# Closing output projection after attention: PSUM pools of the first token tile and order of its last products

A Trainium2 kernel in Tile, reviewed for correctness before it was run.

## The reference

~~~python
import math
import jax, jax.numpy as jnp
from jax import lax
import numpy as np
D_MODEL = 1024
BATCH = 1
SEQ = 512
DEPTH = 2
N_A = DEPTH // 2
N_B = DEPTH - N_A
CONV_W = 3
HEAD_DIM = 64
N_HEADS = D_MODEL // HEAD_DIM
N_KV_HEADS = 4
GROUP = N_HEADS // N_KV_HEADS
WINDOW = 128
BLOCK = 128
ROT_DIM = HEAD_DIM // 4
ROPE_THETA = 500000.0
D_FF = ((8 * D_MODEL // 3 + 255) // 256) * 256
EPS = 1e-6
NEG = -1e30
kernel_name = "yoco_shortconv_swa_sink_hybrid"
def rmsnorm(x, g):
    xf = x.astype(jnp.float32)
    r = lax.rsqrt(jnp.mean(xf * xf, axis=-1, keepdims=True) + EPS)
    return (xf * r).astype(x.dtype) * g
def rope_tables(seq_len, dtype):
    inv_freq = ROPE_THETA ** (-jnp.arange(0, ROT_DIM, 2, dtype=jnp.float32) / ROT_DIM)
    ang = jnp.arange(seq_len, dtype=jnp.float32)[:, None] * inv_freq[None, :]
    return jnp.cos(ang)[:, None, :].astype(dtype), jnp.sin(ang)[:, None, :].astype(dtype)
def partial_rotary(t, cos, sin):
    half = ROT_DIM // 2
    t1, t2, rest = t[..., :half], t[..., half:ROT_DIM], t[..., ROT_DIM:]
    return jnp.concatenate([t1 * cos - t2 * sin, t2 * cos + t1 * sin, rest], axis=-1)
def causal_depthwise_conv3(u, w):
    s = u.shape[1]
    up = jnp.pad(u, ((0, 0), (CONV_W - 1, 0), (0, 0)))
    return up[:, 0:s] * w[0] + up[:, 1:s + 1] * w[1] + up[:, 2:s + 2] * w[2]
def short_conv_mixer(h, w_in, conv_w, w_out):
    bcx = h @ w_in
    b_gate, c_gate, u = jnp.split(bcx, 3, axis=-1)
    y = b_gate * causal_depthwise_conv3(c_gate * u, conv_w)
    return y @ w_out
def swiglu(h, w_gate_up, w_down):
    g, u = jnp.split(h @ w_gate_up, 2, axis=-1)
    return (jax.nn.silu(g) * u) @ w_down
def sliding_window_sink_attention(q, k, v, sinks):
    bsz, s = q.shape[0], q.shape[1]
    nb = s // BLOCK
    qb = q.reshape(bsz, nb, BLOCK, N_KV_HEADS, GROUP, HEAD_DIM)
    def with_prev(t):
        tb = t.reshape(bsz, nb, BLOCK, N_KV_HEADS, HEAD_DIM)
        prev = jnp.concatenate([jnp.zeros_like(tb[:, :1]), tb[:, :-1]], axis=1)
        return jnp.concatenate([prev, tb], axis=2)
    kk, vv = with_prev(k), with_prev(v)
    scale = 1.0 / math.sqrt(HEAD_DIM)
    scores = jnp.einsum('bnqhgd,bnkhd->bnhgqk', qb, kk).astype(jnp.float32) * scale
    qi = jnp.arange(BLOCK)[:, None]
    kj = jnp.arange(2 * BLOCK)[None, :]
    diff = BLOCK + qi - kj
    band = (diff >= 0) & (diff < WINDOW)
    not_pad = (jnp.arange(nb)[:, None, None] > 0) | (kj[None] >= BLOCK)
    valid = band[None] & not_pad
    scores = jnp.where(valid[None, :, None, None], scores, NEG)
    sink = jnp.broadcast_to(
        sinks.astype(jnp.float32).reshape(N_KV_HEADS, GROUP)[None, None, :, :, None, None],
        scores.shape[:-1] + (1,))
    probs = jax.nn.softmax(jnp.concatenate([scores, sink], axis=-1), axis=-1)[..., :-1]
    out = jnp.einsum('bnhgqk,bnkhd->bnqhgd', probs.astype(v.dtype), vv)
    return out.reshape(bsz, s, N_HEADS * HEAD_DIM)
def setup_inputs(seed: int = 0) -> dict:
    key = jax.random.key(seed)
    ks = jax.random.split(key, 24)
    f32 = jnp.float32
    D, F = D_MODEL, D_FF
    QD = N_HEADS * HEAD_DIM
    KVD = N_KV_HEADS * HEAD_DIM
    def nrm(k, shape, fan_in):
        return jax.random.normal(k, shape, f32) * (fan_in ** -0.5)
    def gain(k, shape):
        return 1.0 + 0.05 * jax.random.normal(k, shape, f32)
    return {
        "x": jax.random.normal(ks[0], (BATCH, SEQ, D), f32),
        "a_pre_norm": gain(ks[1], (N_A, D)),
        "a_w_in": nrm(ks[2], (N_A, D, 3 * D), D),
        "a_conv_w": nrm(ks[3], (N_A, CONV_W, D), CONV_W),
        "a_w_out": nrm(ks[4], (N_A, D, D), D),
        "a_post_norm": gain(ks[5], (N_A, D)),
        "ffn_pre_norm": gain(ks[6], (DEPTH, D)),
        "ffn_w_gate_up": nrm(ks[7], (DEPTH, D, 2 * F), D),
        "ffn_w_down": nrm(ks[8], (DEPTH, F, D), F),
        "ffn_post_norm": gain(ks[9], (DEPTH, D)),
        "kv_norm": gain(ks[10], (D,)),
        "w_kv": nrm(ks[11], (D, 2 * KVD), D),
        "b_pre_norm": gain(ks[12], (N_B, D)),
        "b_w_q": nrm(ks[13], (N_B, D, QD), D),
        "b_sinks": 0.5 * jax.random.normal(ks[14], (N_B, N_HEADS), f32),
        "b_w_o": nrm(ks[15], (N_B, QD, D), QD),
        "b_post_norm": gain(ks[16], (N_B, D)),
    }
def reference(x, a_pre_norm, a_w_in, a_conv_w, a_w_out, a_post_norm,
              ffn_pre_norm, ffn_w_gate_up, ffn_w_down, ffn_post_norm,
              kv_norm, w_kv,
              b_pre_norm, b_w_q, b_sinks, b_w_o, b_post_norm):
    bsz, s, _ = x.shape
    cos, sin = rope_tables(s, x.dtype)
    h = x
    for l in range(DEPTH):
        if l < N_A:
            mix = short_conv_mixer(rmsnorm(h, a_pre_norm[l]), a_w_in[l], a_conv_w[l], a_w_out[l])
            h = h + rmsnorm(mix, a_post_norm[l])
        else:
            j = l - N_A
            if j == 0:
                kv = rmsnorm(h, kv_norm) @ w_kv
                k_sh, v_sh = jnp.split(kv, 2, axis=-1)
                k_sh = partial_rotary(k_sh.reshape(bsz, s, N_KV_HEADS, HEAD_DIM), cos, sin)
                v_sh = v_sh.reshape(bsz, s, N_KV_HEADS, HEAD_DIM)
            q = (rmsnorm(h, b_pre_norm[j]) @ b_w_q[j]).reshape(bsz, s, N_HEADS, HEAD_DIM)
            q = partial_rotary(q, cos, sin)
            attn = sliding_window_sink_attention(q, k_sh, v_sh, b_sinks[j]) @ b_w_o[j]
            h = h + rmsnorm(attn, b_post_norm[j])
        ff = swiglu(rmsnorm(h, ffn_pre_norm[l]), ffn_w_gate_up[l], ffn_w_down[l])
        h = h + rmsnorm(ff, ffn_post_norm[l])
    return h
_drawn_inputs = setup_inputs
def setup_inputs(seed=0):
    import zlib
    import numpy as np
    out = dict(_drawn_inputs(seed))
    spreads = {}
    factors = {'b_sinks': 5.944}
    for name, (base, spread) in spreads.items():
        noise = np.random.default_rng([zlib.crc32(name.encode()), seed]).standard_normal(out[name].shape)
        drawn = base * np.exp(spread * noise) if base else spread * noise
        out[name] = __import__('jax').numpy.asarray(drawn.astype(out[name].dtype))
    for name, factor in factors.items():
        out[name] = (out[name] * factor).astype(out[name].dtype)
    return out
~~~

## The kernel before

This version passed the check below.

Parts that the change does not touch are left out, as marked.

~~~python
from contextlib import ExitStack
import numpy as np
import concourse.bass as bass
import concourse.tile as tile
from concourse import mybir
from concourse._compat import with_exitstack
from concourse.masks import make_identity
F32 = mybir.dt.float32
F32R = mybir.dt.float32r
AF = mybir.ActivationFunctionType
ALU = mybir.AluOpType
PSUM = bass.MemoryType.PSUM
P = 128
D = 1024
S = 512
KT = D // P
F = 2816
NF = F // P
ROUNDS = [(0, 6), (6, 10), (10, 14), (14, 18), (18, 22)]
PLAIN = 2
OPENED = 2
ADDED = (1, 2, 3, 4, 5, 7)
BEGIN = {
# ... lines 24 to 28 left out
CONV = (
    "b2 b3 X1 X2 X6 X5 X7 X3 X4 b4 Y1 Y2 Y6 b5 Y5 Y7 Y3 Y4 c6 P1 P5 P6 P3 u6 P7 P2 P4 b6 w0 c7 u7 w1 b7 w2 w3"
)
CROSS = (2, 6)
LAST = (9, 6, 4, 2)
WARM = 9
LEAD = 2
LINE_LEAD = 3
FIVE = 3
EARLY_IN, REST_IN = 2, 0
ORDER = (
    "R- S0 T0 T1 O- Q0 M0 Q1 Z0 P0 P1 S1 T2 T3 L0 Q2 L1 G M1 E00 E01 k H- g0 Q3 P2 P3 B E10 E11 Z1 z0 W0 L2 L3 A A A N0 W1 W2 N1 W3 g1 z1"
)
ORDER_LATE = (
    "T0 S0 R- g0 M0 T1 G O- P0 Z0 S1 P1 T2 H- g1 T3 L0 L1 W0 E00 P2 E01 M1 P3 L2 Z1 E10 E11 L3 z0 N0 N1 b W1 o- z1 W2 W3"
)
ORDER_LAST = ORDER.replace(" O-", "").replace("L1 G", "L1 O- l y o- G")
NEXT = (0, 1, 2, 3, 4)
STEP = {
# ... lines 48 to 51 left out
N_SLOT, N_WIDE, N_RAW, N_W = 35, 18, 7, 4
BOTH = 4
EARLY = 4
HD = 64
PAIRED = 4
REST = {5: 0, 7: 2, 8: 3}
NH = 16
NKV = 4
NB = 4
EPS = 1e-6
G_APRE, G_KV, G_BPRE = 0, 8, 16
G_FPRE = (24, 32)
G_CONV = 40
N_GAIN = 64
B_CONV, B_ATT, B_FFN = 0, 1, (2, 3)
# ... lines 67 to 88 left out
):
    nc = tc.nc
    E = mybir.EngineType
    ALL = {E.PE, E.DVE, E.Activation, E.Pool}
    const = ctx.enter_context(tc.tile_pool(name="const", bufs=1))
    big = ctx.enter_context(tc.tile_pool(name="big", bufs=N_SLOT))
    wides = ctx.enter_context(tc.tile_pool(name="wides", bufs=N_WIDE))
    wraw = ctx.enter_context(tc.tile_pool(name="wraw", bufs=N_RAW))
    wsp = ctx.enter_context(tc.tile_pool(name="wsp", bufs=N_W))
    small = ctx.enter_context(tc.tile_pool(name="small", bufs=3))
    hbm = ctx.enter_context(tc.tile_pool(name="hbm", bufs=1, space=bass.MemoryType.DRAM))
    ps_mm = ctx.enter_context(tc.tile_pool(name="ps_mm", bufs=4, space=PSUM))
    ps_sc = ctx.enter_context(tc.tile_pool(name="ps_sc", bufs=2, space=PSUM))
    ps_pt = ctx.enter_context(tc.tile_pool(name="ps_pt", bufs=2, space=PSUM))
# ... lines 103 to 106 left out
    def slot(s, dt=F32, w=S):
        return big.tile([P, w], dt, tag="slot", name=name(s), padded_shape=[P, S])
    def wide(s, dt=F32):
        return wides.tile([P, D], dt, tag="wide", name=name(s))
# ... lines 111 to 114 left out
    def bank(s, pool=None):
# ... lines 116 to 118 left out
        return pool.tile([P, S], F32, tag="bank", name=name(s))
    gt = const.tile([P, N_GAIN], F32, name="gt")
    ident = const.tile([P, P], F32, name="ident")
    make_identity(nc, ident)
    ones = const.tile([P, P], F32, name="ones")
    nc.vector.memset(ones, 1.0)
    ones_r = const.tile([P, P], F32R, name="ones_r")
    nc.vector.memset(ones_r.bitcast(F32), 1.0)
    mhalf = const.tile([P, 4], F32, name="mhalf")
    nc.vector.memset(mhalf, -0.5)
    mask = const.tile([P, 2 * P], F32, name="mask")
    snk = const.tile([P, NH], F32, name="snk")
    nsnk = const.tile([P, NH], F32, name="nsnk")
    hs = [None] * NB
    kept = [hbm.tile([P, D], F32, name=f"kept{t}") for t in range(NB)]
    def g(col, k):
        return gt[:, col + k : col + k + 1]
    def fetch(src, n=D):
        raw = wraw.tile([P, D], F32, tag="raw", name=name("raw"))
# ... lines 138 to 148 left out
    def split_weights(src, raw=None, slots=False, eng=nc.vector, held=None):
# ... lines 150 to 164 left out
        hi = wsp.tile([P, D], F32R, tag="whi", name=name("whi"))
        lo = wsp.tile([P, D], F32R, tag="wlo", name=name("wlo"))
        nc.scalar.activation(hi, raw, AF.Copy)
        nc.vector.tensor_tensor(out=lo, in0=raw, in1=hi.bitcast(F32), op=ALU.subtract)
        return hi, lo
    def mm3(out, whi, wlo, xhi, xlo, start, stop, **kw):
        nc.tensor.matmul(out, whi, xlo, start=start, stop=False, **kw)
        nc.tensor.matmul(out, whi, xhi, start=False, stop=False, **kw)
        nc.tensor.matmul(out, wlo, xhi, start=False, stop=stop, **kw)
    def project(ps, w, x, c0=0, c1=S):
        whi, wlo = w
        for k in range(KT):
            kk = slice(k * P, (k + 1) * P)
            mm3(ps[:, c0:c1], whi[:, kk], wlo[:, kk], x[k][0][:, c0:c1], x[k][1][:, c0:c1],
                k == 0, k == KT - 1)
    def unit(ps, t, ws, x, ks, n, k0=0, c0=0, c1=S):
        tk = slice(t * P, (t + 1) * P)
        for k in ks:
# ... lines 183 to 188 left out
    first = [wraw.tile([P, D], F32, tag="raw", name=name("raw")) for _ in range(3)]
# ... lines 190 to 209 left out
    class Update:
        def __init__(self, mix, gain, gpres):
            self.mix, self.gpres, self.gain = mix, gpres, gain
            self.s, self.v, self.r = (
                small.tile([P, n], F32, tag=tag, name=name(tag))
# ... lines 215 to 294 left out
        def split(self, n, f, hf):
# ... lines 296 to 308 left out
            )
        def keep(self, b, hf, vector=False):
            for i in range(2):
                if (i, hf, b // 2) not in self.parts:
# ... lines 313 to 348 left out
    class Ahead:
# ... lines 350 to 352 left out
        def fetch(self, n):
            for _ in range(n):
                if self.srcs:
                    self.raws.append(fetch(self.srcs.pop(0)))
        def slots(self):
            self.ready.append(split_weights(None, self.raws.pop(0), True))
            self.fetch(1)
        def hi(self):
            raw = self.raws.pop(0)
            hi = wsp.tile([P, D], F32R, tag="whi", name=name("whi"))
            lo = wsp.tile([P, D], F32R, tag="wlo", name=name("wlo"))
            nc.scalar.activation(hi, raw, AF.Copy)
            self.begun = raw, hi, lo
        def lo(self):
            raw, hi, lo = self.begun
            nc.vector.tensor_tensor(out=lo, in0=raw, in1=hi.bitcast(F32), op=ALU.subtract)
            self.ready.append((hi, lo))
            self.fetch(1)
        def one(self):
            self.hi()
            self.lo()
    class Raw:
# ... lines 375 to 378 left out
        def fetch(self, behind=False):
            self.tile, c = wraw.tile([P, D], F32, tag="raw", name=name("raw")), 0
            for src, n in zip(self.srcs, self.widths):
                dst = self.tile[:, c : c + n]
                if len(src.shape) == 3:
# ... lines 384 to 389 left out
    class Job:
        alone = slots = False
        begun = None
        def __init__(self, raws, run, then=None, make=None):
            self.raws, self.run, self.then, self.make = raws, run, then, make
        def add(self):
            if callable(self.make):
                self.make()
            elif self.make:
                raw = self.raws[0].tile
                nc.vector.tensor_tensor(out=raw, in0=raw, in1=self.raws[1].tile, op=ALU.add)
        def prepare(self):
# ... lines 402 to 405 left out
            if self.slots:
                self.w = split_weights(None, raw, True)
                return
            hi = wsp.tile([P, D], F32R, tag="whi", name=name("whi"))
            lo = wsp.tile([P, D], F32R, tag="wlo", name=name("wlo"))
            self.begun = nc.scalar.activation(hi[:, :n], raw, AF.Copy)
            nc.vector.tensor_tensor(out=lo[:, :n], in0=raw, in1=hi[:, :n].bitcast(F32),
                                    op=ALU.subtract)
            self.w = hi, lo
    def in_line(jobs, late, paced=True):
        raws = []
        for j, job in enumerate(jobs):
            for raw in job.raws:
                if raw not in raws:
                    raws.append(raw)
                raw.last = j
        n = [0]
# ... lines 423 to 433 left out
        for j, job in enumerate(jobs):
            if job.run:
                job.run(job)
            prepare(j + LINE_LEAD)
            if not paced and j + LINE_LEAD < len(jobs) and jobs[j + LINE_LEAD].begun is not None:
                pace[0] = jobs[j + LINE_LEAD].begun
            if paced and j + LINE_LEAD < len(jobs):
                issue(1 + len(issues) // 6, jobs[j + LINE_LEAD].begun)
            for _ in range(1 if paced or len(late) < 6 else 2):
                if late and not job.alone:
                    late.pop(0)()
            late += job.then() or [] if job.then else []
    class Sums:
        def __init__(self, blocks, shape, every=True):
            self.blocks = blocks
            n = 4 if every else 2
            self.sums = [hbm.tile(shape, F32, name=name("hsum")) for _ in range(n)]
# ... lines 451 to 460 left out
    def issue(n, behind=None):
        for dst, src, op in issues[:n]:
# ... lines 463 to 469 left out
            if behind is not None:
                tc.add_manual_dep(
# ... lines 472 to 485 left out
    def sum_on(at, behind=None):
        issue(len(issues), behind)
        if at in BEGIN:
            summing.append(sums_of[BEGIN[at]])
        for x in summing:
            x.step()
        summing[:] = [x for x in summing if x.steps]
    def pair_sums(gr, to):
# ... lines 494 to 500 left out
        t = [(e[:, :256], e[:, 256:])]
        to.append(t)
        def first():
            nc.scalar.activation(h, a11, AF.Copy)
# ... lines 505 to 509 left out
        def split(src):
            hi, lo = slot("ahi", F32R), slot("alo", F32R)
            nc.scalar.activation(hi, src, AF.Copy)
            nc.vector.tensor_tensor(out=lo, in0=src, in1=hi.bitcast(F32), op=ALU.subtract)
            t.append((hi, lo))
        parts = [first, lambda: add(s1, s2, a22, a21, a11), lambda: add(s3, s4, a11, a21, a12)]
        return parts + [lambda src=src: split(src) for src in (*sums, gr[:, S:])]
# ... lines 517 to 521 left out
    def seven(acts, n, mix, first):
        banks, left_of = {}, {p: n for p in range(1, 8)}
        chain = {1: "X", 6: "X", 7: "X", 4: "X", 5: "Z", 3: "Z", 2: "Y"}
        pools = {"X": ps_mm, "Y": ps_pt, "Z": ps_sc}
        into = {1: (0, 0), 2: (0, 0), 6: (0, 1), 3: (0, 1), 5: (1, 1), 7: (1, 1), 4: (1, 0)}
        begun = set()
        def product(p, ks, hi, lo):
            bs = chain[p]
            opened = bs not in banks
            if opened:
                banks[bs] = [bank("p" + bs.lower(), pools[bs]) for _ in range(2)]
            for n, k in enumerate(ks):
                kk = slice(n * S, (n + 1) * S)
                left_of[p] -= 1
                for r in range(2):
                    ah, al = left(acts[k], p, r)
                    mm3(banks[bs][r], ah, al, hi[:, kk], lo[:, kk], opened and n == 0,
                        left_of[p] == 0 and p in (4, 3, 2), skip_group_check=True)
            if left_of[p]:
                return
            i, half = into[p]
            for r in range(2):
# ... lines 544 to 546 left out
                m = mix[t][:, half * S : (half + 1) * S]
                if first and (t, half) not in begun:
                    begun.add((t, half))
                    nc.scalar.activation(m, banks[bs][r], AF.Copy, scale=1.0 - 2 * half)
                else:
# ... lines 552 to 557 left out
    epsv = small.tile([P, 4], F32, tag="epsv", name=name("epsv"))
    cols = small.tile([P, 4], F32, tag="cols", name=name("cols"))
    ws = [[wsp.tile([P, D], F32R, tag=tag, name=name(tag)) for tag in ("whi", "wlo")]
          for _ in range(3)]
    begun = [[bank("pcub", ps_mm if 3 * f + i < 4 else ps_sc) for i in range(3)]
             for f in range(2)]
    sums = small.tile([P, 8], F32, tag="sums", name=name("sums"))
# ... lines 565 to 584 left out
    SUMMED = {5: (0, 0, 1.0), 7: (0, 1, 1.0), 6: (1, 1, -1.0), 4: (1, 0, -1.0)}
# ... lines 586 to 608 left out
    warm = small.tile([P, 1], F32, tag="warm", name=name("warm"))
    nc.scalar.activation(warm, ones[:, 0:1], AF.Copy)
    idle = bank("idle", ps_pt)
    for _ in range(WARM):
        nc.tensor.matmul(idle[:, :P], ones, ones, start=True, stop=True)
    def first_hi(i, c0, c1):
        nc.scalar.activation(ws[i][0][:, c0:c1], first[i][:, c0:c1], AF.Copy)
    def first_lo(i, c0, c1):
        nc.vector.tensor_tensor(out=ws[i][1][:, c0:c1], in0=first[i][:, c0:c1],
                                in1=ws[i][0][:, c0:c1].bitcast(F32), op=ALU.subtract)
    def token_hi(k):
        nc.scalar.activation(xs[k][0], xt[k], AF.Copy, scale=g(G_APRE, k))
# ... lines 621 to 625 left out
    FIRST = {0: [(0, 0, P), (0, P, 384)], 1: [(0, 384, 768)], 2: [(0, 768, D), (1, 0, S)],
             4: [(1, S, D)], 5: [(2, 0, S)], 6: [(2, S, D)]}
    for k in range(KT):
# ... lines 629 to 639 left out
        for n in range(9):
            i, t = (n % 3, n // 3) if k == 0 else (n // 3, n % 3)
            n = 3 * k + t
            whi, wlo = (w[:, n % KT * P : (n % KT + 1) * P] for w in ws[n // KT])
            nc.tensor.matmul(begun[0][t], (whi, wlo, whi)[i], xs[k][i == 2],
                             start=k == i == 0, stop=k == KT - 1 and i == 2)
    later += [fetch(w_in[1, t]) for t in range(len(later), 3)]
# ... lines 647 to 651 left out
    tc.keep_in_program_order(nc.sync.dma_start(snk, sinks.partition_broadcast(P)))
    ws = [split_weights(None, raw, True) for raw in later[:2]]
    for k in range(4):
        scaled(k)
    square(0)
    square(1)
    for k in range(2):
        combine(k)
    ws.append(split_weights(None, later[2], True))
    square(2)
    for p in SUMMED:
        sum_hi(p, 0)
    square(3)
    for k in range(2, 4):
        combine(k)
    project(begun[1][0], ws[0], xs)
    v = small.tile([P, 4], F32, tag="v", name=name("v"))
    nc.vector.scalar_tensor_tensor(out=v, in0=sums[:, :4], scalar=EPS, in1=sums[:, 4:],
# ... lines 670 to 675 left out
    sum_lo(7, 0)
    project(begun[1][1], ws[1], xs)
    dg, dhi, dlo = slot("dg"), slot("dhi", F32R), slot("dlo", F32R)
    for b in range(NB):
# ... lines 680 to 688 left out
    res = Update(mix_c, B_CONV, [G_FPRE[0]])
    res.leaves = True
    res.eps = [epsv[:, t : t + 1] for t in range(NB)]
    def conv(f, gr=None, br=None):
# ... lines 693 to 696 left out
        if f < KT // 2:
            if f % 2 == 0:
                both.append(wide("yy"))
            y = both[-1][:, f % 2 * S : (f % 2 + 1) * S]
        else:
# ... lines 702 to 722 left out
        def split():
            hi, lo = slot("yhi", F32R), slot("ylo", F32R)
            nc.scalar.activation(hi, y, AF.Copy)
            nc.vector.tensor_tensor(out=lo, in0=y, in1=hi.bitcast(F32), op=ALU.subtract)
            ys.append((hi, lo))
        def end():
            if f >= KT // 2:
# ... lines 730 to 743 left out
    BEGUN = {"X": {3: "c3"}, "Y": {6: "c4", 3: "c5"}}
    def gate_job(f, pool):
        def products(job):
            ps = bank("pcub", pool)
            project(ps, job.w, xs)
            brs[f] = slot("bry")
            nc.scalar.activation(brs[f], ps, AF.Copy)
        return Job([Raw(w_in[f, 2])], products, begin("c2") if f == 3 else None)
    def cross_jobs(f, c):
        a11, a12, a21, a22 = (Raw(w_cu[f // 2 - 1, b]) for b in range(4))
        both_of = Raw()
        pools = {"X": ps_mm, "Y": ps_pt, "Z": ps_sc}
        chain = {1: "X", 6: "X", 7: "X", 4: "X", 5: "Z", 3: "Z", 2: "Y"}
        banks, kept = {}, []
# ... lines 758 to 771 left out
        def take(p):
# ... lines 773 to 775 left out
            if p in (1, 6):
                nc.scalar.activation(st, x, AF.Copy)
            elif p == 5:
                nc.scalar.activation(u, z, AF.Copy)
            elif p == 2:
                nc.vector.tensor_tensor(out=g0, in0=tiles(y), in1=tiles(st), op=ALU.add)
            elif p == 3:
                nc.vector.tensor_tensor(out=g1, in0=tiles(z), in1=tiles(st), op=ALU.add)
            elif p == 7:
                nc.vector.tensor_tensor(out=u, in0=x, in1=u, op=ALU.add)
            else:
# ... lines 787 to 789 left out
        def run(p):
            def products(job):
# ... lines 792 to 795 left out
                if opened:
                    banks[c] = bank("g" + c.lower(), pools[c])
                whi, wlo = job.w
                for e in range(2):
                    for k in range(4):
                        kk = slice(e * S + k * P, e * S + (k + 1) * P)
                        mm3(banks[c][:, e * 256 : (e + 1) * 256], whi[:, kk], wlo[:, kk],
                            *factors[p][k], opened and e == k == 0,
                            e == 1 and k == 3 and p in (2, 3, 4), skip_group_check=True)
                take(p)
            return products
# ... lines 807 to 819 left out
    def conv_jobs(f, pools):
        pss, steps_of = [], []
        def run(i):
            def products(job):
                if i == 0:
                    steps_of.extend(conv(f))
                pss.append(bank("pcub", pools[i]))
                project(pss[i], job.w, xs)
            return products
        def then(i):
            def steps():
# ... lines 831 to 841 left out
                if f == KT - 1:
                    for part in parts:
                        part()
                    return []
                return parts
            return steps
        return [Job([Raw(w_in[f, i])], run(i), then(i)) for i in range(3)]
    pr = bank("pr", ps_pt)
    nc.tensor.matmul(pr, ones_r, dlo, start=True, stop=False)
    nc.tensor.matmul(pr, ones_r, dhi, start=False, stop=True)
    for p in SUMMED:
        sum_lo(p, 1)
    factors.update(cross_factors())
    project(begun[1][2], ws[2], xs)
    opened = [conv(f) for f in range(2)]
    def late():
        pace[0] = nc.scalar.activation(rows2, pr, AF.Square)
        parts = []
        for f in range(2):
            first, second, taps, third, end = opened[f]
            first(begun[f][0])
            second(begun[f][1])
            parts += [taps, lambda third=third, f=f: third(begun[f][2])]
            begin(f"c{f}")()
        return parts + end()
    product = seven(acts, 2, mix_c, True)
    b11, b12, b22, b21 = (Raw(w_ob[b]) for b in range(4))
    line = {
        f"P{p}": Job(raws, lambda job, p=p: product(p, range(2), *job.w), None, len(raws) > 1)
        for p, *raws in ((1, b11), (5, b11, b12), (6, b11, b22), (3, b22), (7, b12, b22),
                         (2, b21), (4, b11, b21))
    }
    pools = {"p": ps_pt, "m": ps_mm, "s": ps_sc}
    for f, pool in zip(range(*CROSS), "ppmm"):
        line[f"b{f}"] = gate_job(f, pools[pool])
    for f, c in zip(range(*CROSS, 2), "XY"):
        line.update(cross_jobs(f, c))
    for f, of in zip(range(CROSS[1], KT), ("mms", "spm")):
        for c, job in zip("cub", conv_jobs(f, [pools[p] for p in of])):
            line[f"{c}{f}"] = job
    for n in range(4):
        line[f"w{n}"] = closing = Job([Raw(w_out[n // 2, n % 2])], None)
        closing.slots = True
    in_line([line[n] for n in CONV.split()], late, False)
    ws = [line[f"w{n}"].w for n in range(4)]
    opening.close()
    def tile_done(res, t, square=True):
        if t > 0:
            res.mean2(t - 1)
        res.scale(t, 0)
        res.mean(t)
        if t > 0:
            res.norm(t - 1)
        res.scale(t, 1)
        res.update(t)
        if square:
            res.square(t)
    def close(ws, x, k0, res, ahead, each=2, sooner=False):
        n = len(x) - k0
        def part(ps, t, half, ks):
            unit(ps, t, ws[len(ws) // 2 * half :], x, ks, n, k0)
        begun = [bank("pmix", ps_mm) for _ in range(2)]
        for half in range(2):
            part(begun[half], 0, half, range(n - 1))
            for _ in range(each if half == 0 or each > 1 else 0):
                ahead.one()
        for t in range(NB):
            for half in range(2):
                if t == 0:
                    ps = begun[half]
                    part(ps, t, half, range(n - 1, n))
                else:
                    ps = bank("pmix", ps_mm)
                    if (t, half) == (NB - 1, 1):
                        lead = 3 if sooner else 2
                        part(ps, t, half, range(lead))
                        for ts in ((0,), (1,)) if sooner else ((0, 1),):
                            for b in range(4):
                                res.turn(b, ts)
                        part(ps, t, half, range(lead, n))
                        if sooner:
                            res.split(0, 0, 0)
                            res.take(t, 0, last)
                            res.split(0, 1, 0)
                            res.take(t, 1, ps)
                            res.split(0, 2, 0)
                            res.split(0, 3, 0)
                            res.square_mix(t, 0)
                            res.square_mix(t, 1)
                            res.square(NB - 2)
                            continue
                        for f in range(4):
                            res.split(0, f, 0)
                        res.square_mix(t, 0)
                        res.square(NB - 2)
                        res.scale(t, 0)
                    else:
                        part(ps, t, half, range(n))
                        if sooner and t == NB - 1:
                            last = ps
                            continue
                res.take(t, half, ps)
                if (t, half) != (NB - 1, 0):
                    res.square_mix(t, half)
            if t < NB - 1:
                tile_done(res, t, square=t < NB - 2)
    def last_tile(res, pieces, ahead=None):
        def some(i):
            for n, *f in pieces[i]:
                if n == "do":
                    f[0]()
                elif n == "keep":
                    res.keep(f[0], 0, f[1])
                elif n == "weights":
                    ahead.slots()
                else:
# ... lines 958 to 977 left out
    with tc.manual_schedule(engines=ALL):
        close(ws, ys, 0, res, ahead)
    def ffn(l, before, ahead, gain, gpres, following):
        xs = before.x[0]
        pair = []
        def gate_pair(pg, pu):
            if not pair:
                pair.append(wide("gr"))
            j = len(pair) - 1
            pair.append(None)
            gr = pair[0][:, j * S : (j + 1) * S]
            nc.scalar.activation(gr, pg, AF.Silu)
# ... lines 990 to 995 left out
        class Opening:
            def __init__(self, q):
                self.ws = ahead.ready[q], ahead.ready[OPENED + q]
                self.x = bank("gx", ps_mm)
                self.st, self.gr = slot("st"), wide("gr")
            def products(self, *ks):
                for k in ks:
                    whi, wlo = self.ws[k // 4]
                    for e in range(2):
                        kk = slice(e * S + k % 4 * P, e * S + (k % 4 + 1) * P)
                        mm3(self.x[:, e * 256 : (e + 1) * 256], whi[:, kk], wlo[:, kk],
                            *(a[:, :256] for a in xs[k]), e == k == 0, e == 1 and k == KT - 1,
                            skip_group_check=True)
            def one(self):
                nc.scalar.activation(self.st, self.x, AF.Copy)
# ... lines 1011 to 1013 left out
        def gate_jobs(q, factors, out, to, then):
# ... lines 1015 to 1024 left out
            chain = {1: "X", 6: "X", 7: "X", 4: "X", 5: "Z", 3: "V" if five else "Z", 2: "Y"}
            pools = {"X": ps_mm, "Y": ps_pt, "V": ps_pt, "Z": ps_sc}
            if q == 0:
                pools = {"X": ps_sc, "Y": ps_pt, "V": ps_pt, "Z": ps_mm}
            banks, kept = {}, []
            early = opened_pairs[q] if q < OPENED else None
            def tiles(a):
                return a.rearrange("p (e c) -> p e c", e=2)
            def take(p):
# ... lines 1034 to 1039 left out
                if early and p == 6:
                    both = slot("st")
                    kept.append(both)
                    add(both, x, st)
                elif early and p == 5:
                    add(u, z, st)
                elif early and p == 3:
                    add(g1, tiles(z), tiles(kept[3]))
                elif early and p == 4:
                    add(st, x, st)
                elif early and p == 7:
                    add(u, x, u)
                elif p == 2:
                    add(g0, tiles(y), tiles(st))
                elif p == 5:
                    if not five:
                        nc.scalar.activation(u, z, AF.Copy)
# ... lines 1057 to 1061 left out
                    add(st, u, st)
                elif p == 3:
                    add(g1, tiles(v if five else z), tiles(st))
                else:
# ... lines 1066 to 1078 left out
            def run(p):
                def products(job):
                    if not kept:
                        kept.extend([early.st, slot("st"), early.gr] if early
                                    else [slot("st"), slot("st"), wide("gr")])
                    whi, wlo = job.w
                    c = chain[p]
                    opened = c not in banks
                    if opened:
                        banks[c] = ([bank("g" + c.lower(), pools[c]) for _ in range(2)]
                                    if c in broad else bank("g" + c.lower(), pools[c]))
                    steps = [(e, k, slice(e * S + k * P, e * S + (k + 1) * P))
                             for e in range(2) for k in range(4)]
                    kw = {"skip_group_check": True}
                    if c in broad:
                        for e, k, kk in steps:
                            nc.tensor.matmul(banks[c][e], whi[:, kk], factors[p][k][2],
                                             start=opened and k == 0, stop=False, **kw)
                        for e, k, kk in steps:
                            nc.tensor.matmul(banks[c][e][:, :256], wlo[:, kk], factors[p][k][0],
                                             start=False, stop=k == 3 and p in (4, 5), **kw)
                    else:
                        for e, k, kk in steps:
                            mm3(banks[c][:, e * 256 : (e + 1) * 256], whi[:, kk], wlo[:, kk],
                                *factors[p][k][:2], opened and e == k == 0,
                                e == 1 and k == 3 and p in ((4, 3) if early else (2, 3)),
# ... lines 1105 to 1115 left out
        def pair_acts(gr, to):
            for c in (0, S):
                hi, lo = slot("ahi", F32R), slot("alo", F32R)
                nc.scalar.activation(hi, gr[:, c : c + S], AF.Copy)
                nc.vector.tensor_tensor(out=lo, in0=gr[:, c : c + S], in1=hi.bitcast(F32),
                                        op=ALU.subtract)
                to.append((hi, lo))
        def down_jobs(kps, acts, first, sums, then):
            cs = [range(i, min(i + 2, len(kps))) for i in range(0, len(kps), 2)]
# ... lines 1125 to 1144 left out
            for job in jobs[: None if len(cs) == 1 else -6]:
                job.alone = True
            return jobs
        acts = [[] for _ in ROUNDS]
        mix = [None] * NB
        with tc.manual_schedule(engines=ALL):
# ... lines 1151 to 1154 left out
            last_tile(before, [
                [(0, 4)],
                [(0, 5), ("keep", 0, False), ("do", first.one)],
                [("do", second.one)],
                [("keep", 1, True), (0, 6), (0, 7), ("keep", 3, True)],
                [("keep", 2, False), ("weights",)]], ahead)
            first.products(4, 5)
            second.products(4, 5)
# ... lines 1163 to 1182 left out
            def plain_job(n):
                def run(job):
                    pss.append(bank("pgu", ps_mm))
                    project(pss[n], ahead.ready[2 * OPENED + n], xs)
                def then():
# ... lines 1188 to 1196 left out
            for rd, (f0, f1) in enumerate(ROUNDS):
# ... lines 1198 to 1206 left out
                down = down_jobs(range(f0 // 2, f1 // 2), acts[rd], rd == 0,
                                 sums_of[f"d{l}{rd}"],
                                 lambda rd=rd: sum_on(f"{l}s{rd}"))
                behind_one.append(down)
            n = f1 - f0
            def weights(half, j):
                return w_dn[l, half : 4 - half : 3 - 2 * half, f0 // 2 + j]
            closing = [Job([Raw(weights(half, j))], None) for half in range(2) for j in range(2)]
            for at, job in zip(LAST, closing):
                job.slots = True
                jobs.insert(len(jobs) - at, job)
            if l == 0:
# ... lines 1219 to 1225 left out
        for t in range(NB):
            hs[t] = wide("h")
            nc.sync.dma_start(hs[t], kept[t])
        ws = [job.w for job in closing]
        if gpres:
            ahead = Ahead(following)
            with tc.manual_schedule(engines=ALL):
                close(ws, acts[-1], 0, res, ahead, sooner=True)
            return res, ahead
        with tc.manual_schedule(engines=ALL):
            for t in range(NB):
                for half in range(2):
                    if (t, half) == (NB - 1, 1):
                        for c in (0, 256):
                            ps = bank("pmix")
                            unit(ps[:, :256], t, ws[2:], acts[-1], range(n), n, 0, c, c + 256)
                            res.take_quarter(t, c, ps)
                            if not c:
                                res.update(t - 1, S, D)
                                nc.sync.dma_start(out[t - 1], hs[t - 1])
                    else:
                        ps = bank("pmix")
                        unit(ps, t, ws[2 * half :], acts[-1], range(n), n)
                        res.take(t, half, ps)
                        res.square_mix(t, half)
# ... lines 1251 to 1265 left out
    wk, wv = ahead.ready[:2], ahead.ready[2:4]
    pk = [bank("pk", ps_mm) for _ in range(2)]
    pv2 = [bank("pv", ps_mm) for _ in range(2)]
    pv = [pv2[j // 2][:, (j % 2) * 256 : (j % 2 + 1) * 256] for j in range(NB)]
    def values(j, k):
# ... lines 1271 to 1273 left out
        mm3(pv[j], xkv[k][0][:, tk], xkv[k][1][:, tk], w[0][:, kk], w[1][:, kk],
            k == 0 and j % 2 == 0, k == KT - 1 and j % 2 == 1, skip_group_check=True)
    swap = [(i + 8) % 16 if i < 16 else i for i in range(32)]
    ctab, stab = slot("ctab"), slot("stab")
# ... lines 1278 to 1290 left out
    def rope(ps, eng):
        sh, a = rope_begin(ps)
        rope_turn(sh, eng)
        return rope_add(sh, a, eng)
    def rope_split(a, eng, large=False):
        hi, lo = halves("rhl", F32R) if large else (slot("rhi", F32R), slot("rlo", F32R))
        nc.scalar.activation(hi, a, AF.Copy)
        eng.tensor_tensor(out=lo, in0=a, in1=hi.bitcast(F32), op=ALU.subtract)
        return hi, lo
    class Queries:
# ... lines 1301 to 1303 left out
        def weights(self):
            self.w = split_weights(w_q[self.t])
        def project(self, part):
            if part == 0:
                self.ps = bank("pq", ps_pt if self.t < 2 else ps_mm)
            whi, wlo = self.w
            for k in (2 * part, 2 * part + 1):
                kk = slice(k * P, (k + 1) * P)
                mm3(self.ps, whi[:, kk], wlo[:, kk], *xq[k], k == 0, k == KT - 1)
        def rotate(self, eng=nc.gpsimd):
            self.rot = rope(self.ps, eng)
        def split(self, eng=nc.gpsimd):
            self.hi, self.lo = rope_split(self.rot, eng, True)
    class Heads:
        def __init__(self, t):
# ... lines 1319 to 1323 left out
        def scores(self, half):
            khi, klo = ks[self.t // 4]
            qhi, qlo = qs[self.t].hi, qs[self.t].lo
            pool = ps_mm if half and self.t in NEXT else ps_sc
            self.pss[half] = pss = [bank("psc", pool) for _ in range(2)]
            for i, cc in self.spans(half):
                n = 2 * half + i
# ... lines 1331 to 1334 left out
                for i, (x, y) in enumerate(((qhi, klo), (qhi, khi), (qlo, khi))):
                    for e, r in enumerate(rows):
                        nc.tensor.matmul(pss[e][:, cc], x[r, q], y[r, kk], start=i == 0,
                                         stop=i == 2)
        def maxima(self, half):
            pss = self.pss[half]
            nm = small.tile([P, 2, 2], F32, tag="nm", name=name("nm"))
# ... lines 1342 to 1352 left out
        def exponents(self, half, i):
            pe, nm = self.pe[half], self.nm[half]
            if i == 0:
                se = small.tile([P, 2, 2], F32, tag="se", name=name("se"))
                rs = small.tile([P, 2, 2], F32, tag="rs", name=name("rs"))
# ... lines 1358 to 1369 left out
        def normalise(self, half):
# ... lines 1371 to 1373 left out
            rd = small.tile([P, 2, 2], F32, tag="rd", name=name("rd"))
# ... lines 1375 to 1381 left out
        def turn(self, j):
            pt = bank("pt", ps_pt)
            nq = 2 if j < NB - 1 else 1
            for e in range(2):
                for typ in range(nq):
                    n = j + typ
                    c = (n % 2) * 256 + (P if typ == 0 and n > 0 else 0)
                    nc.tensor.transpose(
                        pt[:, (e * nq + typ) * P : (e * nq + typ + 1) * P],
                        self.pe[n // 2][e][:, c : c + P], ident,
# ... lines 1392 to 1404 left out
        def weigh(self, j):
            q = slice(min(j, NB - 2) * P, min(j, NB - 2) * P + 256)
            parts = self.turned[j][:2]
            if self.t < PAIRED:
                if j == 0:
                    self.po = bank("po", ps_mm)
                for e in range(2):
                    hi, lo = (vo[j][:, c + e * HD : c + e * HD + P] for c in (0, 256))
                    mm3(self.po[:, q], hi, lo, *(p[:, e * 256 : (e + 1) * 256] for p in parts),
                        j == 0 and e == 0, j == NB - 1 and e == 1, skip_group_check=True)
                return
            if j == 0:
                self.po = [bank("po", ps_mm) for _ in range(2)]
            for i, p in enumerate(parts):
                for e in range(2):
                    nc.tensor.matmul(self.po[e][:, q], vn[j][:, e * P : (e + 1) * P],
                                     p[:, e * 256 : (e + 1) * 256], start=i == j == 0,
                                     stop=i == 1 and j == NB - 1, skip_group_check=True)
        def join(self):
            if self.t < PAIRED:
# ... lines 1425 to 1437 left out
        def halves(self):
# ... lines 1439 to 1443 left out
            nc.vector.tensor_tensor(out=lo, in0=self.whole, in1=hi.bitcast(F32), op=ALU.subtract)
            at.append((hi, lo))
    class Early:
        def __init__(self, u):
            self.half, self.t = u // NB, u % NB
        def project(self):
            self.ps = bank("pe", ps_mm)
            unit(self.ps, self.t, early_w[2 * self.half :], at, range(EARLY), EARLY)
        def out(self):
# ... lines 1453 to 1678 left out
def kernel(**inputs):
# ... lines 1680 to 1683 left out
    for n, a in _lay_out(**inputs).items():
        arrays[f"in_{n}_dram"] = a
        args.append(nc.dram_tensor(f"in_{n}_dram", a.shape, mybir.dt.from_np(a.dtype),
                                   kind="ExternalInput").ap())
    args.append(nc.dram_tensor("out_0_dram", (NB, P, D), F32, kind="ExternalOutput").ap())
# ... lines 1689 to 1693 left out
~~~

## The change

The closing projection of the attention layer starts its first token tile with every contraction block except the last, because the last head's split arrives late. The change puts the second of the two opening accumulators into the score pool, so that it does not wait for a bank of the main matmul pool. It also reorders the last block's products: both column halves first use the high part, which is ready sooner, and only then the low part. The sums per bank and the other callers of the routine stay as they were.

~~~diff
--- before.py
+++ after.py
@@ -897,20 +897,34 @@
         if square:
             res.square(t)
     def close(ws, x, k0, res, ahead, each=2, sooner=False):
         n = len(x) - k0
+        def last_products():
+            hi, lo = (a[:, :P] for a in x[-1])
+            ws_of = []
+            for half in range(2):
+                w, k = ws[len(ws) // 2 * half + (n - 1) // 2], (n - 1) % 2
+                ws_of.append([a[:, k * S : (k + 1) * S] for a in w])
+            for ps, (whi, wlo) in zip(begun, ws_of):
+                nc.tensor.matmul(ps, hi, wlo, start=False, stop=False)
+                nc.tensor.matmul(ps, hi, whi, start=False, stop=False)
+            for ps, (whi, wlo) in zip(begun, ws_of):
+                nc.tensor.matmul(ps, lo, whi, start=False, stop=True)
         def part(ps, t, half, ks):
             unit(ps, t, ws[len(ws) // 2 * half :], x, ks, n, k0)
-        begun = [bank("pmix", ps_mm) for _ in range(2)]
+        begun = [bank("pmix", pool) for pool in (ps_mm, ps_sc if each == 1 else ps_mm)]
         for half in range(2):
             part(begun[half], 0, half, range(n - 1))
             for _ in range(each if half == 0 or each > 1 else 0):
                 ahead.one()
         for t in range(NB):
             for half in range(2):
                 if t == 0:
                     ps = begun[half]
-                    part(ps, t, half, range(n - 1, n))
+                    if each > 1:
+                        part(ps, t, half, range(n - 1, n))
+                    elif half == 0:
+                        last_products()
                 else:
                     ps = bank("pmix", ps_mm)
                     if (t, half) == (NB - 1, 1):
                         lead = 3 if sooner else 2
~~~

## The check

The check is the build for the chip, then a run in the instruction-level simulator with its race detector on. The run must end, and the outputs must be finite and agree with the reference within bounds. The ways it can end:

A. it passes
B. a data race: two accesses to the same memory (SBUF, PSUM or DRAM) that nothing orders, a PSUM bank conflict among them
C. a semaphore race: a wait that different increments can meet, or an increment or clear that is not ordered with a wait and can change what the wait sees
D. deadlock or hang: instructions wait on each other for ever, whether the build finds the cycle, the simulator stops, or the run times out
E. NaN or inf turns up in an output or on the way
F. wrong values: finite, but they differ from the reference by more than the check allows
G. a read of memory that was never written or still holds another tile's data, or an access out of bounds
H. the build refuses the kernel: no space, an operand or instruction that the hardware rules do not allow, or a check of the builder such as low-precision accumulation
I. the chip stops the program with an error

## The review, before the run

**Which calls change.** Everything new depends on `each`. The visible calls, `close(ws, ys, 0, res, ahead)` and `close(ws, acts[-1], 0, res, ahead, sooner=True)`, keep `each=2`. For them the pool tuple is `(ps_mm, ps_mm)` and `part(ps, t, half, range(n - 1, n))` still runs. Only a caller with `each=1` takes the new path. That call is not shown. `Early` sums `range(EARLY)` of `at`, so it is very likely the attention projection, with `k0 = EARLY = 4`, eight entries in `at` and `n = 4`.

**Indices.** `x[-1]` is `x[k0 + n - 1]`, because `n = len(x) - k0` and nothing in `close` appends to `x`. `at.append((hi, lo))` gives two elements, so the unpacking fits. `a[:, :P]` is the token slice for t = 0.

For the weights, n = 4 gives `ws[2 * half + 1]` and columns `512:1024`. A `[P, D]` tile holds two 512-column blocks. The closing jobs build two such tiles per half, and the last FFN calls `unit` with `ws[2 * half :]`. This matches two blocks per tile. The body of `unit` is hidden, so this rests on those callers.

**Accumulation.** `mm3(out, whi, wlo, xhi, xlo)` issues (hi, wlo), (hi, whi), (lo, whi) when the activation is stationary. `last_products` issues the same three per bank in the same order, with `stop=True` on the last. `start=False` is right because `range(n - 1)` already opened each bank at k = 0. That opening covers all 512 columns, so no stale PSUM is summed. The two groups interleave in different banks, so neither clears the other's written-bits. Two groups were already open together before the change. The result should be bit-identical.

**Both halves complete once.** At `half == 0`, `last_products()` finishes both banks. At `half == 1` nothing is issued and `ps = begun[1]` is taken. There is no double add and no missing block.

**PSUM slots.** The pools hold 4 + 2 + 2 banks. In the main pool, `begun[0]` now needs one slot where two were needed, so pressure there falls. In `ps_sc`, `begun[1]` needs one of two slots. Earlier users are score banks, read by the maxima. Head 7 is not in `NEXT`, so both of its score halves use `ps_sc`.

Those readers feed the transposes and `weigh` of the same head. These produce `at[-1]`, which is already in the list when `close` runs. The releases therefore precede the new write in program order.

The bank is freed by `res.take(0, 1, ps)`, long before the `res.turn` calls at t = 3, which may want `ps_sc` or `ps_pt`. With `manual_schedule(engines=ALL)` the listed engines keep the written order, and every data wait points backwards in the trace. A cycle would need both `ps_sc` slots held by tiles whose last reader comes after `close` starts, and no visible code does that.

**Data ordering.** Tile tracks `hi` (ScalarE), `lo` (VectorE), the bank writes and the read in `take`. There is no hand-made semaphore here. For t = 0, the last `lo` is read only by the two final matmuls, after its producer. Matmuls keep program order on TensorE.

**Operand rules.** The operands are the same float32r views as before: a `[P, 128]` stationary tile, a 512-column moving operand and one full bank as output. `ps_sc` banks have the same `[P, S]` F32 shape through `bank`.

**Closures.** `begun` is assigned after `last_products` is defined but before it is called. `n`, `ws` and `x` are parameters or locals of `close`. The conditional inside the pool tuple binds only to its second element.

**SBUF lifetimes.** `ahead.one()` is called as often and at the same points. The TensorE order differs only within the six last products, so no weight or activation slot lives materially longer.

**Least trusted place.** The `ps_sc` slot for `begun[1]` deserves the least trust, because the attention tail and `Update.turn` are not shown and could hold that pool. Second is the assumed block layout inside `unit`.

A 0.93, B 0.006, C 0.003, D 0.028, E 0.002, F 0.016, G 0.007, H 0.007, I 0.001

Forecast: A.

## The result

The version passed the check. It also gave the right result on a Trainium2 chip.

## Which parts matter

Each of these was run through the same check:

- the change without its part at lines 912 to 912 (from `part(ps, t, half, range(n - 1, n))`) of the kernel before: passed the check

## Why

The check passed on the full version, and a Trainium2 chip also gave the right result. The change without its part at line 912 passed the check too. That run keeps `part(ps, t, half, range(n - 1, n))` for every caller, so `last_products` is defined and never called. It tests the pool move alone.

**The pool move.** `begun[1]` takes a `ps_sc` slot only where `each == 1`. The score banks of `Heads.scores` come earlier in the code, and the first matmul into `begun[1]` is the possible waiter after them. Those banks are read by the maxima of the same head, and these reads lead to the entry of `x` that `close` consumes last. The holders' last readers therefore appear to stand before the waiter.

`res.take(t, half, ps)` for t = 0 and half 1 is the last use of `begun[1]` in the printed code, so a later user of `ps_sc` waits backwards in the code. A score bank whose last reader stood after `close` under `tc.manual_schedule(engines=ALL)` could have closed a cycle. Two runs with the move ended, so no such cycle exists here.

**Accumulation of the last block.** The `range(n - 1)` trip opened both banks. `start=False` keeps those sums and `stop=True` falls on the last of three products per bank. With `start=True` on the first product, the earlier three blocks would have been overwritten, counting n = 4 from `EARLY = 4` and eight entries in `at`. That slip was not run.

The groups open together lie in different banks. The Trainium skill's page on PSUM limits the clearing done by a group's first matmul to the bank it writes and the quadrants it touches, so neither group disturbs the other.

**Each block added once.** `elif half == 0:` calls `last_products()` on one trip only. A plain `else` would have called it again at half 1, after `begun[0]` was taken, and would have added the last block twice into `begun[1]`. That was not run.

**Indices.** `x[-1]` is entry `k0 + n - 1`. The weight tile is `(n - 1) // 2` and the column block is `(n - 1) % 2`; with n = 4 these are 1 and 1, the second half of the second tile. The right values confirm that this agrees with `unit`, whose body is left out.

The product order (hi, wlo), (hi, whi), (lo, whi) is that of `mm3` with the activation first, as in the call in `seven`. If `unit` calls it the same way, each bank receives the same additions in the same order as before.

**Reading beside writing.** In the new order the (lo, whi) product for `begun[1]` can run while `take` reads `begun[0]`. The two sit in different pools, hence in different banks, so this is not a bank conflict.

The evidence does not settle whether the change saves time, nor whether the regrouping works with both accumulators left in `ps_mm`; that combination was not run. The one call with `each == 1` is in a left-out part.

## On a chip

The check already counts a PSUM bank conflict as a data race and compares the values with the reference. On the chip, by the skill's PSUM page, a collision ends with an error status and a wrongly cleared group gives wrong numbers with no error. The chip run reported here gave the right result, so neither showed in that run. Nothing shown tells whether the kernel got faster.

## The review in hindsight

The forecast of A was right. The step that decided it was gating every new path on `each`, then counting the calls: "At `half == 0`, `last_products()` finishes both banks. At `half == 1` nothing is issued and `ps = begun[1]` is taken." Together with the `start=False` check and the index check, that covers the value risks visible in the change.

The place named as least trusted, the `ps_sc` slot, was the sensible one. The run without the part of the change at line 912 isolates the pool move and passed.

The block layout inside `unit` was inferred from other callers and the caller with `each=1` from `Early`; both were marked as assumptions. The passing run bears out the layout; the caller is still not shown.

One small omission is that the review did not look at `take` reading `begun[0]` while the last products still write `begun[1]`. Separate banks make it harmless.

## What to carry to other kernels

When an accumulator moves to another pool, list the earlier users of that pool in code order and check that their last readers precede the new first write, and that the new tile's last read precedes the next user. When the products of two open groups that each have their own start flag are interleaved, check that the groups lie in different banks or quadrants, that only the first matmul of each carries the start flag, and that a helper which finishes both is called on one trip only. Running the pool move without the regrouping shows that the move stands by itself.
